# A change to a kernel

A Trainium2 kernel in Tile for eight cores. Each change is traced through the code before it is run; then its result is given, and at the end why.

## The inputs

From the reference program:

~~~python
D_MODEL = 1024
BATCH = 1
SEQ = 256
DEPTH = 2
MIX_WIDTH = D_MODEL
CONV_WIDTH = MIX_WIDTH // 2
CONV_GROUPS = 4
CONV_WIN = 31
DN_WIDTH = MIX_WIDTH - CONV_WIDTH
DN_HEADS = 4
DN_HEAD_DIM = DN_WIDTH // DN_HEADS
SHORT_CONV = 4
CHUNK = 64
D_FF_DENSE = 2816
N_EXPERTS = 8
TOP_K = 2
D_FF_EXPERT = 3584
N_DENSE = (DEPTH + 1) // 2
N_MOE = DEPTH // 2
DEEPNORM_ALPHA = (2 * DEPTH) ** 0.25
DEEPNORM_BETA = (8 * DEPTH) ** -0.25
LN_EPS = 1e-5
RMS_EPS = 1e-6
L2_EPS = 1e-6
IN_SIZES = (CONV_WIDTH, CONV_WIDTH, DN_WIDTH, DN_WIDTH, DN_WIDTH, DN_WIDTH, DN_HEADS, DN_HEADS)
IN_COLS = sum(IN_SIZES)
IN_SPLITS = tuple(int(s) for s in np.cumsum(IN_SIZES)[:-1])
kernel_name = "hybrid_conformer_deltanet_deepnorm_moe"
_drawn_inputs = setup_float32
def setup_float32(seed: int = 0) -> dict:
    key = jax.random.key(0)
    ks = jax.random.split(key, 24)
    f32 = jnp.float32
    nrm = lambda k, shape, scale: jax.random.normal(k, shape, f32) * scale
    dt = jnp.exp(jax.random.uniform(ks[8], (DEPTH, DN_HEADS), f32, np.log(1e-3), np.log(1e-1)))
    return {
        "x": nrm(ks[0], (BATCH, SEQ, D_MODEL), 1.0),
        "w_in": nrm(ks[1], (DEPTH, D_MODEL, IN_COLS), D_MODEL ** -0.5),
        "conv_dw_w": nrm(ks[2], (DEPTH, CONV_WIN, CONV_WIDTH), CONV_WIN ** -0.5),
        "conv_dw_b": nrm(ks[3], (DEPTH, CONV_WIDTH), 0.02),
        "conv_ln_g": 1.0 + nrm(ks[4], (DEPTH, CONV_WIDTH), 0.02),
        "conv_ln_b": nrm(ks[5], (DEPTH, CONV_WIDTH), 0.02),
        "short_conv_w": nrm(ks[6], (DEPTH, SHORT_CONV, 3 * DN_WIDTH), SHORT_CONV ** -0.5),
        "a_log": jnp.log(jax.random.uniform(ks[7], (DEPTH, DN_HEADS), f32, 1.0, 16.0)),
        "dt_bias": dt + jnp.log(-jnp.expm1(-dt)),
        "out_norm_g": 1.0 + nrm(ks[9], (DEPTH, DN_HEAD_DIM), 0.02),
        "w_out": nrm(ks[10], (DEPTH, MIX_WIDTH, D_MODEL), MIX_WIDTH ** -0.5 * DEEPNORM_BETA),
        "ln_mix_g": 1.0 + nrm(ks[11], (DEPTH, D_MODEL), 0.02),
        "ln_mix_b": nrm(ks[12], (DEPTH, D_MODEL), 0.02),
        "ffn_w_gate": nrm(ks[13], (N_DENSE, D_MODEL, D_FF_DENSE), D_MODEL ** -0.5),
        "ffn_w_up": nrm(ks[14], (N_DENSE, D_MODEL, D_FF_DENSE), D_MODEL ** -0.5),
        "ffn_w_down": nrm(ks[15], (N_DENSE, D_FF_DENSE, D_MODEL), D_FF_DENSE ** -0.5 * DEEPNORM_BETA),
        "router_w": nrm(ks[16], (N_MOE, D_MODEL, N_EXPERTS), D_MODEL ** -0.5),
        "moe_w_gate": nrm(ks[17], (N_MOE, N_EXPERTS, D_MODEL, D_FF_EXPERT), D_MODEL ** -0.5),
        "moe_w_up": nrm(ks[18], (N_MOE, N_EXPERTS, D_MODEL, D_FF_EXPERT), D_MODEL ** -0.5),
        "moe_w_down": nrm(ks[19], (N_MOE, N_EXPERTS, D_FF_EXPERT, D_MODEL), D_FF_EXPERT ** -0.5 * DEEPNORM_BETA),
        "ln_ffn_g": 1.0 + nrm(ks[20], (DEPTH, D_MODEL), 0.02),
        "ln_ffn_b": nrm(ks[21], (DEPTH, D_MODEL), 0.02),
    }
def setup_float32(seed=0):
    import zlib
    import numpy as np
    out = dict(_drawn_inputs(seed))
    spreads = {}
    factors = {'conv_dw_b': 4.045, 'conv_ln_g': 5.105, 'conv_ln_b': 5.693, 'out_norm_g': 8.0}
    for name, (base, spread) in spreads.items():
        noise = np.random.default_rng([zlib.crc32(name.encode()), seed]).standard_normal(out[name].shape)
        drawn = base * np.exp(spread * noise) if base else spread * noise
        out[name] = __import__('jax').numpy.asarray(drawn.astype(out[name].dtype))
    for name, factor in factors.items():
        out[name] = (out[name] * factor).astype(out[name].dtype)
    return out
def setup_inputs():
    return {k: jnp.asarray(v).astype(jnp.bfloat16) for k, v in setup_float32(0).items()}
~~~

## The kernel

This version passes the check below. Parts that the changes do not touch are left out, as marked.

~~~python
import ml_dtypes
import numpy as np
from concourse import bass, mybir
F32 = mybir.dt.float32
BF16 = mybir.dt.bfloat16
I32 = mybir.dt.int32
U32 = mybir.dt.uint32
AF = mybir.ActivationFunctionType
OP = mybir.AluOpType
AX = mybir.AxisListType
G8 = [list(range(8))]
ALL = ("core_a", "core_b", "hbm")
ALPHA = float(4 ** 0.25)
LN_EPS = 1e-5
RMS_EPS = 1e-6
L2_EPS = 1e-6
NSLOT = 8
def input_shard_spec():
    return {
        "conv_dw_w": (None, None, ALL),
        "conv_dw_b": (None, ALL),
        "out_norm_g": (None, "hbm"),
# ... lines 23 to 31 left out
def _consts():
    p = np.arange(128)
    i, j = np.meshgrid(p, p)
    f = {}
    f["ident"] = (i == j)
    f["triu"] = (j <= i)
    f["iota8"] = np.broadcast_to(np.arange(8)[None, :], (128, 8))
    g = {}
    g["ident"] = (i == j)
    g["e64"] = (np.arange(64)[None, :] == (p % 64)[:, None])
    lo = j > i
# ... lines 43 to 49 left out
    g["m128L"] = lo & (i // 32 != j // 32)
    res = []
    for h in (f, g):
        offs, o = {}, 0
        for n in h:
            offs[n] = (o, h[n].shape[1])
            o += h[n].shape[1]
        res += [np.ascontiguousarray(np.concatenate([h[n].astype(np.float32) for n in h], axis=1)), offs]
    return res
def kernel(tc, ins, outs):
    nc = tc.nc
    V, S, PE, PL, SY = nc.vector, nc.scalar, nc.tensor, nc.gpsimd, nc.sync
# ... lines 62 to 65 left out
    cdram = nc.inline_tensor(carr, name="kconsts")
    bdram = nc.inline_tensor(barr.astype(ml_dtypes.bfloat16), name="kbconsts")
    with tc.sbuf_pool(name="cst", bufs=1) as cp, tc.sbuf_pool(name="wts", bufs=1) as wp, \
            tc.sbuf_pool(name="act", bufs=1) as ap_, tc.psum_pool(name="ps", bufs=6) as pp, \
            tc.psum_pool(name="py", bufs=1) as py:
        def mm(o, l, r, start=True, stop=True):
            return PE.matmul(o, l, r, start=start, stop=stop)
        def psum(shape, dt=F32):
            return pp.tile(shape, dt, name="mmp", tag="mmp")
        SHARED = {"xtok": ("b4", 2), "rf": ("b4", 2), "xa": ("b4", 2), "lvf": ("b4", 2),
                  "th": ("t2", 1), "xr": ("t2", 1), "yb": ("gb", 1), "xg": ("b4", 2),
                  "sg": ("t1", 2), "cvv": ("t1", 2), "tv": ("t1", 2), "bar": ("t1", 2),
                  "mt": ("ft", 2), "hT": ("hp", 1), "P": ("E8", 1), "Pg": ("ML", 1), "PgT": ("sq", 1),
                  "ct": ("t1", 2), "cn": ("z", 1)}
        def sb(shape, dt, name, bufs=1):
            tag, bufs = SHARED.get(name, (name, bufs))
            return ap_.tile(shape, dt, name=name, tag=tag, bufs=bufs)
        def bc(a, shape):
            return a.to_broadcast(shape)
        order = mybir.DependencyInfo(mybir.DependencyClass.NoSync, mybir.DependencyReason.DATA)
        acts = {"set": None, "since": []}
        def act(**kw):
            i_ = S.activation(**kw)
            if acts["set"] is not None:
                tc.add_manual_dep(i_.ins, acts["set"].ins.name, order, reason="table set")
            acts["since"].append(i_)
            return i_
        def tables(name):
            i_ = S.preload_act_table_set(name)
            for k in acts["since"]:
                tc.add_manual_dep(i_.ins, k.ins.name, order, reason="table set")
            if acts["set"] is not None:
                tc.add_manual_dep(i_.ins, acts["set"].ins.name, order, reason="table set")
            acts["set"], acts["since"] = i_, []
        tables("natural_log_exp_and_others")
        epsc = cp.tile([128, 4], F32, name="epsc")
# ... lines 102 to 104 left out
        def rsqrt(o, i, eps):
            act(out=o, in_=i, func=AF.Ln, bias=eps)
            act(out=o, in_=o, func=AF.Exp, scale=-0.5)
        def gate_div(o, e, num):
            V.tensor_scalar(out=e, in0=e, scalar1=1.0, scalar2=None, op0=OP.add)
            V.reciprocal(out=e, in_=e)
            V.tensor_tensor(out=o, in0=num, in1=e, op=OP.mult)
        xtok = sb([128, 2, 1024], BF16, "xtok")
        SY.dma_start(out=xtok[:], in_=ins["x"][0].rearrange("(j p) d -> p j d", p=128))
        cb = cp.tile([128, barr.shape[1]], BF16, name="cb")
        cf = cp.tile([128, carr.shape[1]], F32, name="cf")
        def C(n):
            o, w = coff[n]
            return cf[:, o:o + w]
        def CB(n):
            o, w = boff[n]
            return cb[:, o:o + w]
        ident, e64 = CB("ident"), CB("e64")
        def gated(inst, after):
            if after is not None:
                tc.add_manual_dep(inst.ins, after.ins.name,
                                  mybir.DependencyInfo(mybir.DependencyClass.Sync, mybir.DependencyReason.DATA),
                                  reason="load order")
        def load(o, i, after=None, eng=None):
            gated((eng or SY).dma_start(out=o, in_=i), after)
        def load_win(l, after=None, w=None):
            first = w is None
            if first:
                w = wp.tile([128, 8, 520], BF16, name="win", tag="win", bufs=1)
            W = ins["w_in"][l].rearrange("(k p) c -> p k c", p=128)
# ... lines 135 to 145 left out
        def load_wout(l, after=None):
            w = wp.tile([128, 8, 1024], BF16, name="wout", tag="wout", bufs=1)
            W = ins["w_out"][l]
            load(w[0:64], W[0:512, :].rearrange("(r p) d -> p r d", p=64), after)
            load(w[64:128], W[512:1024, :].rearrange("(r p) d -> p r d", p=64), after)
            return w
# ... lines 152 to 158 left out
        SCW = ins["short_conv_w"].rearrange("l j c -> (l j) c")
        w0 = wp.tile([128, 8, 520], BF16, name="win", tag="win", bufs=1)
# ... lines 161 to 185 left out
        def slot(extra=0):
            if extra == 1:
                x1 = wp.tile([128, 8, 520], BF16, name="win", tag="win", bufs=1)
                x2 = wp.tile([128, 8, 1024], BF16, name="wout", tag="wout", bufs=1)
                x1, x2 = x1[:].rearrange("p a b -> p (a b)"), x2[:].rearrange("p a b -> p (a b)")
                extras.append([x2[:, k * 2048:(k + 1) * 2048] for k in range(1, 4)])
                return x1[:, 0:2048], x1[:, 2048:4096], x2[:, 0:2048]
            if extra == 2:
                return tuple(extras[0])
            return tuple(wp.tile([128, 2048], BF16, name=n, tag=n, bufs=NSLOT) for n in ("mg", "mu", "md"))
        extras = []
        s1, s2 = slot(), slot()
        FG = ins["ffn_w_gate"][0].rearrange("(k p) c -> p k c", p=128)
        FU = ins["ffn_w_up"][0].rearrange("(k p) c -> p k c", p=128)
# ... lines 200 to 205 left out
        def load_ffn(after):
            load(fda, ins["ffn_w_down"][0, 0:256].rearrange("(k p) d -> p k d", p=128), after)
            load(fdb, ins["ffn_w_down"][0, 256:352], after)
        rw = wp.tile([128, 8, 8], BF16, name="rw")
# ... lines 210 to 213 left out
        moe_w, tiles, unit = [], [], [0]
        def preload(n, after=None):
            for _ in range(n):
                gidx, kind = divmod(unit[0], 3)
                unit[0] += 1
                e, i = divmod(gidx, 7)
                if kind == 0:
                    t = slot(max(0, gidx - 7) if gidx < 10 else 0)
                    moe_w.append((t[0][:].rearrange("p (k c) -> p k c", k=8), t[1][:].rearrange("p (k c) -> p k c", k=8), t[2][:].rearrange("p (k d) -> p k d", k=2)))
                src = (Wg[e, :, :, i * 256:(i + 1) * 256], Wu[e, :, :, i * 256:(i + 1) * 256], Wd[e, :, 2 * i:2 * i + 2, :])[kind]
                load(moe_w[gidx][kind], src, after)
        zer4 = cp.tile([128, 512], BF16, name="zer4")
        V.memset(zer4[:], 0.0)
        zer = zer4[:, 0:128]
        onesd = cp.tile([128, 128], BF16, name="onesd")
        V.memset(onesd[:], 1.0 / 1024)
        ones1 = cp.tile([128, 128], BF16, name="ones1")
        V.memset(ones1[:], 1.0)
        ones5 = cp.tile([128, 64], BF16, name="ones5")
        V.memset(ones5[0:64, :], 1.0 / 512)
        V.memset(ones5[64:128, :], 1.0 / 128)
        onesf = cp.tile([128, 128], F32, name="onesf")
        PL.memset(onesf[:], 1.0)
        rwf = cp.tile([128, 8, 8], F32, name="rwf")
        pcol = cp.tile([128, 154], F32, name="pcol")
        acol = cp.tile([128, 4], F32, name="acol")
        dqs, dcs = [], []
        def prep_small():
            psa = psum([128, 58], BF16)
            PE.transpose(psa[:], stA[:], ident[0:58, 0:58])
            V.tensor_copy(out=pcol[:, 0:58], in_=psa[:])
            pal = psum([128, 4])
            mm(pal[:], ones1[0:1, :], alr[:])
            act(out=acol[:, 0:2], in_=pal[:, 0:2], func=AF.Exp)
            V.tensor_copy(out=acol[:, 2:4], in_=pal[:, 2:4])
        def prep_small2():
            psb = psum([128, 96], BF16)
            PE.transpose(psb[:], stB[:], ident[0:96, 0:96])
            V.tensor_copy(out=pcol[:, 58:154], in_=psb[:])
        def prep(l):
            dq = wp.tile([128, 3, 4, 128], BF16, name="dq%d" % l)
            def diag(E, k):
                E.tensor_tensor(out=dq[:, k], in0=ident.unsqueeze(1).to_broadcast([128, 4, 128]),
                                in1=pcol[:, 34 + 8 * k + 4 * l:38 + 8 * k + 4 * l].unsqueeze(2).to_broadcast([128, 4, 128]), op=OP.mult)
            diag(V if l == 0 else PL, 1)
            dc = wp.tile([128, 16, 64], BF16, name="dc%d" % l)
            PL.tensor_tensor(out=dc[:], in0=e64.unsqueeze(1).to_broadcast([128, 16, 64]),
                             in1=pcol[:, 16 * l:16 * l + 16].unsqueeze(2).to_broadcast([128, 16, 64]), op=OP.mult)
            diag(PL, 0)
            PL.tensor_tensor(out=dq[0:64, 2, :, 0:64], in0=ident[0:64, 0:64].unsqueeze(1).to_broadcast([64, 4, 64]),
                             in1=pcol[0:64, 50 + 4 * l:54 + 4 * l].unsqueeze(2).to_broadcast([64, 4, 64]), op=OP.mult)
            dqs.append(dq)
            dcs.append(dc)
        def lnp(l, k):
            o = 58 + 32 + 16 * k + 8 * l
            return pcol[:, o:o + 8]
        def follow(i_, after):
            if after is not None:
                tc.add_manual_dep(i_.ins, after.ins.name, order, reason="order")
            return i_
        def warm(n, after):
            if n == 0:
                return
            pz = psum([128, 512])
            for _ in range(n):
                i_ = mm(pz[:], zer, zer4[:])
                if after is not None:
                    tc.add_manual_dep(i_.ins, after.ins.name, order, reason="clock")
        def exchange(dst, src, **kw):
            with tc.collective(replica_groups=G8, shared_outs=[dst], sems=1) as cc:
                (recv,) = cc.sems
                inc = cc.remote_dma_broadcast_einops(dst, src, remote_sem=recv, **kw)
                cc.wait_inc(recv, inc, acquire=[dst])
        lnlast = [None]
        def layernorm(pm, xres, g, b, nwarm):
            B3 = [128, 8, 32]
            z = sb(B3, F32, "z")
            zz = sb([128, 8, 2, 32], BF16, "zz")
            V.scalar_tensor_tensor(out=z[:], in0=xres[:], scalar=ALPHA, in1=pm, op0=OP.mult, op1=OP.add)
            act(out=zz[:, :, 1, :], in_=z[:], func=AF.Square)
            V.tensor_copy(out=zz[:, :, 0, :], in_=z[:])
            pst = psum([128, 2, 32])
            for c in range(8):
                i_ = mm(pst[:], onesd[:], zz[:, c], start=c == 0, stop=c == 7)
            warm(nwarm, i_)
            st = sb([128, 2, 32], F32, "st")
            V.tensor_copy(out=st[:], in_=pst[:])
            v = sb([128, 32], F32, "lnv")
            V.tensor_tensor(out=v[:], in0=st[:, 0], in1=st[:, 0], op=OP.mult)
            V.tensor_tensor(out=v[:], in0=st[:, 1], in1=v[:], op=OP.subtract)
            i_ = V.tensor_scalar(out=v[:], in0=v[:], scalar1=0.0, scalar2=None, op0=OP.max)
            rsqrt(v[:], v[:], LNE)
            follow(V.tensor_tensor(out=z[:], in0=z[:], in1=st[:, 0].unsqueeze(1).to_broadcast(B3), op=OP.subtract), i_)
            V.tensor_tensor(out=z[:], in0=z[:], in1=g.unsqueeze(2).to_broadcast(B3), op=OP.mult)
            xb = sb(B3, BF16, "xb", bufs=2)
            xo = sb(B3, F32, "xo", bufs=2)
            H3 = [128, 4, 32]
            for h in range(2):
                hs = slice(4 * h, 4 * h + 4)
                V.tensor_tensor(out=z[:, hs], in0=z[:, hs], in1=v[:].unsqueeze(1).to_broadcast(H3), op=OP.mult)
                lnlast[0] = V.tensor_tensor(out=xb[:, hs], in0=z[:, hs], in1=b[:, hs].unsqueeze(2).to_broadcast(H3), op=OP.add)
                PL.tensor_tensor(out=xo[:, hs], in0=z[:, hs], in1=b[:, hs].unsqueeze(2).to_broadcast(H3), op=OP.add)
            return xo, xb
        def gather_x(xb):
            xT = sb([128, 8, 8, 32], BF16, "xT")
            with tc.collective(replica_groups=G8, shared_outs=[xT[:]], sems=1) as cc:
                (recv,) = cc.sems
                inc = 0
                for h in range(2):
                    hs = slice(4 * h, 4 * h + 4)
                    inc += cc.remote_dma_broadcast_einops(xT[:, :, hs].rearrange("p r c t -> p r (c t)"), xb[:, hs].rearrange("p c t -> p (c t)"),
                                                          remote_sem=recv, repeat="R p f -> S p R f")
                cc.wait_inc(recv, inc, acquire=[xT[:]])
            return xT
        warm(10, None)
        xT = sb([128, 8, 8, 32], BF16, "xT")
        for c4 in range(2):
            pt = psum([128, 4, 2, 128], BF16)
            for c in range(4):
                for j in range(2):
                    PE.transpose(pt[:, c, j, :], xtok[:, j, (4 * c4 + c) * 128:(4 * c4 + c + 1) * 128], ident)
            for c in range(4):
                src = pt[:, c].rearrange("p j (r t) -> p (j r) t", t=32)
                (V.tensor_copy if c4 else S.copy)(out=xT[:, :, 4 * c4 + c, :], in_=src)
        prep_small()
        prep(0)
        xown = sb([128, 8, 32], F32, "xo", bufs=2)
        V.tensor_copy(out=xown[:], in_=xT[:, bass.ds(pid_v, 1), :, :].rearrange("p o c t -> p (o c) t"))
        def sigm(e, x, after=None):
            follow(act(out=e, in_=x, func=AF.Exp, scale=-1.0), after)
            act(out=e, in_=e, func=AF.Ln, bias=1.0)
            return act(out=e, in_=e, func=AF.Exp, scale=-1.0)
        def mixer(l, xT, xown, npre):
            w = win[l]
            def proj(lo, n=128):
                p = psum([n, 256])
                for c in range(8):
                    i_ = mm(p[:], w[:, c, lo:lo + n], xT[:, :, c, :], start=c == 0, stop=c == 7)
                return p, i_
            hold = py.tile([128, 512], F32, name="pyA", tag="pyA", bufs=1)
            hold2 = py.tile([128, 512], F32, name="pyB", tag="pyB", bufs=1)
            hp = sb([128, 3, 259], BF16, "hp")
            PL.memset(hp[:, :, 0:3], 0.0)
            hc = sb([128, 288], BF16, "hc")
            PL.memset(hc[:, 0:32], 0.0)
            pk, mark0 = proj(256)
            S.copy(out=hp[:, 1, 3:259], in_=pk[:])
            pbr = psum([8, 256])
            def pba_(a, b):
                for c in range(a, b):
                    mm(pbr[:], w[:, c, 512:520], xT[:, :, c, :], start=c == 0, stop=c == 7)
            pba_(0, 4)
            dq, dc = dqs[l], dcs[l]
            pkc = psum([128, 256])
            for j in range(4):
# ... lines 369 to 373 left out
            for c in range(4):
                mm(pcv[:], w[:, c, 0:128], xT[:, :, c, :], start=c == 0, stop=False)
            pba = psum([128, 2, 8])
            for c in range(2):
                PE.transpose(pba[:, c], bar[:, c * 128:(c + 1) * 128], C("ident")[0:8, 0:8])
            for c in range(4, 8):
                mm(pcv[:], w[:, c, 0:128], xT[:, :, c, :], start=False, stop=c == 7)
            qk_ = sb([128, 2, 256], F32, "qk")
            th = sb([128, 2, 256], F32, "th")
# ... lines 383 to 407 left out
            gfin = V.tensor_tensor(out=gh[:, 1], in0=glb[:], in1=gh[:, 0], op=OP.subtract)
            def rows(o, k, m, start=True, stop=False):
                for t_ in range(2):
                    mm(o, gh[:, t_, k:k + 1].to_broadcast([128, 128]), m, start=start and t_ == 0, stop=stop and t_ == 1)
# ... lines 412 to 419 left out
            RA = hold[:, 0:256].rearrange("p (a b) -> p a b", b=128)
            RC = hold[:, 256:512].rearrange("p (a b) -> p a b", b=128)
# ... lines 422 to 444 left out
            EL = sb([128, 2, 128], BF16, "EL")
# ... lines 446 to 452 left out
            BB = sb([128, 2, 2, 128], BF16, "BB", bufs=2)
# ... lines 454 to 460 left out
            def f_q(c):
                return lambda: mm(pq[:], w[:, c, 128:256], xT[:, :, c, :], start=c == 0, stop=c == 7)
            def f_qc(j):
                return lambda: mm(pqc[:], dq[:, 0, j], hp[:, 0, j:j + 256], start=j == 0, stop=j == 3)
            def f_t(m):
                return lambda: mm(pcc[:], dc[:, m], hc[:, 2 * m:2 * m + 256], start=m == 0, stop=m == 15)
            queue += [f_t(m) for m in range(4)] + [f_q(c) for c in range(8)] + [f_t(m) for m in range(4, 16)] + [f_qc(j) for j in range(4)]
            def fill(n, after):
                for _ in range(n):
                    if queue:
                        after = follow(queue.pop(0)(), after)
                return after
# ... lines 473 to 477 left out
            W = sb([128, 2, 2, 128], BF16, "W", bufs=2)
# ... lines 479 to 481 left out
            def ev(c, o, i):
                lastev[c] = (V.tensor_copy if c else S.copy)(out=o, in_=i)
                return lastev[c]
            def both(dst, src):
                for c in range(2):
                    ev(c, dst[:, c], src[c][:])
# ... lines 488 to 491 left out
            NL = sb([128, 2, 2, 128], BF16, "NL")
            ML = sb([128, 2, 2, 128], BF16, "ML")
# ... lines 494 to 525 left out
            T = apply_pow(T4, 5)
# ... lines 527 to 531 left out
            DA = sb([128, 3, 128], BF16, "DA")
            nb = sb([128, 2], F32, "nb")
            fin_ = {}
            def stage(T, k, n, f1, f2, f3):
# ... lines 536 to 540 left out
                B = sb([128, 2, 2, 128], BF16, "BB", bufs=2)
# ... lines 542 to 545 left out
                T = apply_pow(Wn, n, fin_.get("pcs"), fin_.get("cst"))
# ... lines 547 to 554 left out
            def f1a(i_):
                V.tensor_tensor(out=vz[:], in0=pv[:], in1=tvz[:], op=OP.mult)
                V.tensor_scalar(out=src1[64:128], in0=vz[64:128], scalar1=pcol[64:128, 32 + l:33 + l], scalar2=None, op0=OP.mult)
            def f2a():
                V.scalar_tensor_tensor(out=NL[:, 1], in0=pkk[:, 0:2], scalar=-1.0, in1=ML[:, 1], op0=OP.mult, op1=OP.mult)
            def f3a():
                i_ = V.tensor_scalar(out=src1[0:64], in0=pcc[:], scalar1=pcol[0:64, 32 + l:33 + l], scalar2=None, op0=OP.add)
                if l == 0:
                    load_ffn(i_)
                    win.append(load_win(1, i_))
                preload(npre[0], i_)
                act(out=th[:, 0], in_=pqc[:], func=AF.Exp, scale=-1.0)
                act(out=th[:, 0], in_=th[:, 0], func=AF.Ln, bias=1.0)
            T = stage(T, 0, 5, f1a, f2a, f3a)
# ... lines 569 to 571 left out
            RD = hold[:, 0:384].rearrange("p (a b) -> p a b", b=128)
# ... lines 573 to 602 left out
            def f2b():
                fin_["stat"] = conv_stats()
                pnq = psum([128, 256])
                follow(mm(pnq[:], ones1[:], sq[:, 0]), fin_["pcs"])
                follow(act(out=rn[:, 0], in_=pnq[:], func=AF.Ln, bias=L2E), fin_["cs"])
                act(out=rn[:, 0], in_=rn[:, 0], func=AF.Exp, scale=-0.5)
                for c in range(3):
                    follow(act(out=DA[:, c], in_=RD[:, c], func=AF.Exp, bias=nG[:, c:c + 1]), fin_["cs"])
                V.tensor_tensor(out=N10[:], in0=pkk[:, 2], in1=DA[:, 2], op=OP.mult)
            def f3b():
                V.tensor_tensor(out=qn, in0=qk_[:, 0], in1=rn[:, 0], op=OP.mult)
            T = stage(T, 1, 0, f1b, f2b, f3b)
# ... lines 615 to 618 left out
            at = sb([128, 3, 128], BF16, "at")
# ... lines 620 to 663 left out
            on = sb([128, 8, 32], BF16, "on")
# ... lines 665 to 680 left out
            return layernorm(pm[:], xown, lnp(l, 0), lnp(l, 1), 14 if l == 0 else 7), mark0
        def exch_halves(src):
            rf = sb([128, 8, 256], BF16, "rf")
            with tc.collective(replica_groups=G8, shared_outs=[rf[:]], sems=1) as cc:
                (recv,) = cc.sems
                inc = 0
                for h in range(2):
                    inc += cc.remote_dma_broadcast_einops(rf[:, :, 128 * h:128 * h + 128], src[:, h].rearrange("p s c t -> p s (c t)"),
                                                          remote_sem=recv, rearrange="R p S f -> S p R f")
                cc.wait_inc(recv, inc, acquire=[rf[:]])
            return rf
        def reduce_and_norm(src, xown, l):
            rf = exch_halves(src)
            pm = psum([128, 8, 32])
            for r in range(8):
                i_ = mm(pm[:].rearrange("p c t -> p (c t)"), ident, rf[:, r].rearrange("p (h g x) -> p g h x", h=2, g=2), start=r == 0, stop=r == 7)
            return layernorm(pm[:], xown, lnp(l, 2), lnp(l, 3), 14)
        (xown, xb), _ = mixer(0, xT, xown, (0, 2))
# ... lines 699 to 703 left out
        PL.tensor_copy(out=rwf[:], in_=rw[:])
# ... lines 705 to 716 left out
        fsrc = sb([128, 2, 8, 4, 32], BF16, "msrc")
        for d2 in (0, 2, 1, 3):
            pf = psum([128, 2, 256])
            for k in range(2):
                dc = 2 * d2 + k
                for m, mw in ((0, 128), (1, 128), (2, 96)):
                    wd_ = fda[:, m, dc * 128:(dc + 1) * 128] if m < 2 else fdb[:, dc * 128:(dc + 1) * 128]
                    mm(pf[:, k], wd_, hT[0:mw, m], start=m == 0, stop=m == 2)
            i_ = (V.tensor_copy if d2 > 1 else S.copy)(
                out=fsrc[:, d2 % 2, :, 2 * (d2 // 2):2 * (d2 // 2) + 2, :].rearrange("p s c t -> p c s t"),
                in_=pf[:].rearrange("p c (s t) -> p c s t", t=32))
        preload(3, i_)
        xown, xb = reduce_and_norm(fsrc, xown, 0)
        preload(11, lnlast[0])
        xT = gather_x(xb)
        (xown, xb), _ = mixer(1, xT, xown, (3, 7))
        tables("exp_and_others")
        pl = psum([32, 8])
        for c in range(8):
            mm(pl[:], xown[:, c, :], rwf[:, c, :], start=c == 0, stop=c == 7)
        mx = sb([32, 8], F32, "mx")
        lg = sb([32, 8], F32, "lg")
        V.tensor_copy(out=lg[:], in_=pl[:])
        V.max(out=mx[:], in_=lg[:])
        ex = sb([32, 4], F32, "ex")
        V.tensor_tensor(out=ex[:, 0:1], in0=mx[:, 1:2], in1=mx[:, 0:1], op=OP.subtract)
        act(out=ex[:, 1:2], in_=ex[:, 0:1], func=AF.Exp)
        mi = sb([32, 8], U32, "mi")
        V.max_index(out=mi[:], in_max=mx[:], in_values=lg[:])
        mif = sb([32, 8], F32, "mif")
        V.tensor_copy(out=mif[:], in_=mi[:])
        V.tensor_scalar(out=ex[:, 2:3], in0=ex[:, 1:2], scalar1=1.0, scalar2=None, op0=OP.add)
        V.reciprocal(out=ex[:, 2:3], in_=ex[:, 2:3])
        V.tensor_tensor(out=ex[:, 3:4], in0=ex[:, 1:2], in1=ex[:, 2:3], op=OP.mult)
        oh = sb([32, 2, 8], F32, "oh")
        i8 = C("iota8")[0:32]
        for k in range(2):
            V.tensor_scalar(out=oh[:, k], in0=i8, scalar1=mif[:, k:k + 1], scalar2=ex[:, 2 + k:3 + k], op0=OP.is_equal, op1=OP.mult)
        xr = sb([32, 1040], BF16, "xr")
        xr_i = V.tensor_tensor(out=xr[:, 1024:1032], in0=oh[:, 0], in1=oh[:, 1], op=OP.add)
        ptx = [psum([32, 512], BF16) for _ in range(2)]
        for c in range(8):
            i_ = PE.transpose(ptx[c // 4][:, (c % 4) * 128:(c % 4) * 128 + 128], xb[:, c, :], ident)
        S.copy(out=xr[:, 0:512], in_=ptx[0][:])
        V.tensor_copy(out=xr[:, 512:1024], in_=ptx[1][:])
        warm(16, i_)
        xa = sb([128, 2, 1040], BF16, "xa")
        with tc.collective(replica_groups=G8, shared_outs=[xa[:]], sems=1) as cc:
            (recv,) = cc.sems
            inc = 0
            for lo, hi in ((0, 1024), (1024, 1032)):
                for j in range(2):
                    inc += cc.remote_dma_broadcast_einops(xa[:, j, lo:hi], xr[16 * j:16 * j + 16, lo:hi], remote_sem=recv, repeat="R p f -> S (R p) f")
            cc.wait_inc(recv, inc, acquire=[xa[:]])
        cw = sb([128, 2, 2], F32, "cw")
        e0 = pid_v // 2 * 2
        cwv = xa[:, :, bass.ds(1024 + e0, 2)]
        mk = sb([128, 2, 2], BF16, "mk")
        mk_i = V.tensor_scalar(out=mk[:], in0=cwv, scalar1=0.0, scalar2=None, op0=OP.is_gt)
        ppos = psum([128, 3, 2])
        mm(ppos[:, 0:2], CB("triu"), mk[:], start=True, stop=False)
        mm(ppos[:, 1], ones1[:], mk[:, 0], start=False, stop=True)
        for j in range(2):
            mm(ppos[:, 2], ones1[:], mk[:, j], start=j == 0, stop=j == 1)
        pos = sb([128, 2, 2], BF16, "pos")
        V.tensor_tensor(out=pos[:], in0=ppos[:, 0:2], in1=mk[:], op=OP.mult)
        P = sb([128, 2, 2, 128], BF16, "P")
        Pg = sb([128, 2, 2, 128], BF16, "Pg")
        for e in range(2):
            V.tensor_tensor(out=P[:, e], in0=CB("iota").unsqueeze(1).to_broadcast([128, 2, 128]),
                            in1=pos[:, :, e:e + 1].to_broadcast([128, 2, 128]), op=OP.is_equal)
        cnt = sb([1, 2], I32, "cnt")
        cnt_raw = sb([1, 2], F32, "cntr")
        V.tensor_copy(out=cnt_raw[:], in_=ppos[0:1, 2])
        V.tensor_scalar(out=cnt[:], in0=ppos[0:1, 2], scalar1=1.0, scalar2=128.0, op0=OP.max, op1=OP.min)
        big = sb([1, 1], I32, "big")
        V.tensor_tensor(out=big[:], in0=cnt_raw[:, 0:1], in1=cnt_raw[:, 1:2], op=OP.max)
        V.tensor_scalar(out=cw[:], in0=cwv, scalar1=0.5, scalar2=None, op0=OP.mult)
        for e in range(2):
            for j in range(2):
                PL.tensor_scalar(out=Pg[:, j, e], in0=P[:, e, j], scalar1=cw[:, j, e:e + 1], scalar2=None, op0=OP.mult)
        pgs = []
        for _ in range(4):
            pz = psum([128, 2, 2, 128])
            mm(pz[:].rearrange("p a b c -> p (a b c)"), zer, zer4[:], stop=len(pgs) > 0)
            pgs.append(pz)
        xg = sb([128, 2, 8, 128], BF16, "xg")
        shr = []
        def shape(e):
            n_e = PE.value_load(cnt[0:1, e:e + 1], min_val=1, max_val=128)
            sr = PE.shape_register(e)
            PE.move_shape([sr], [[(1, n_e)]])
            shr.append(sr)
        def gather(e, cs=(0, 1, 2, 3)):
            for c4 in cs:
                pg = psum([128, 2, 128])
                for c in range(2):
                    for j in range(2):
                        i_ = mm(pg[:, c], xa[:, j, (2 * c4 + c) * 128:(2 * c4 + c + 1) * 128], P[:, e, j], start=j == 0, stop=j == 1)
                (V.tensor_copy if c4 % 2 else S.copy)(out=xg[:, e, 2 * c4:2 * c4 + 2], in_=pg[:])
        def turn_p(Pg):
            PgT = sb([128, 2, 8, 2, 16], BF16, "PgT")
            ptp = psum([128, 2, 2, 128], BF16)
            for j in range(2):
                for e in range(2):
                    PE.transpose(ptp[:, e, j], Pg[:, j, e], ident)
            for e in range(2):
                V.tensor_copy(out=PgT[:, e].rearrange("p s j q -> p j s q"), in_=ptp[:, e].rearrange("p j (s q) -> p j s q", q=16))
            return PgT
        yb = sb([128, 2, 1024], BF16, "yb")
        ypsum = [py.tile([128, 4, 128], F32, name=n_, tag=n_, bufs=1) for n_ in ("pyA", "pyB")]
        def zero_y():
            for t_ in ypsum:
                mm(t_[:].rearrange("p a b -> p (a b)"), zer, zer4[:], stop=False)
        yT = sb([128, 8, 128], BF16, "yT")
        def down(item):
            e, i, hm, md = item
            if i == 0:
                zero_y()
            for dc in range(8):
                for k in range(2):
                    mm(ypsum[dc // 4][:, dc % 4].shape_from_register(shr[e]), md[:, k, dc * 128:(dc + 1) * 128],
                       hm[:, k].shape_from_register(shr[e]), start=False, stop=i == 6 and k == 1 and dc % 4 == 3)
            if i == 6:
                for q in (0, 2, 1, 3):
                    (V.tensor_copy if q > 1 else S.copy)(out=yT[:, 2 * q:2 * q + 2], in_=ypsum[q // 2][:, 2 * (q % 2):2 * (q % 2) + 2])
        def turn(e):
            for q in (0, 2, 1, 3):
                pt_ = psum([128, 256], BF16)
                for k in range(2):
                    PE.transpose(pt_[:, k * 128:(k + 1) * 128], yT[:, 2 * q + k], ident)
                (V.tensor_copy if q > 1 else S.copy)(out=yb[:, e, 256 * q:256 * q + 256], in_=pt_[:])
        def gate_up(gidx, cs):
            mg, mu, _ = moe_w[gidx]
            e = gidx // 7
            for c in cs if len(cs) < 8 else [None]:
                for wi, ww in ((0, mg), (1, mu)):
                    for k in range(2):
                        for c_ in (cs if c is None else [c]):
                            mm(pgs[gidx % 4][:, wi, k].shape_from_register(shr[e]), ww[:, c_, k * 128:(k + 1) * 128],
                               xg[:, e, c_].shape_from_register(shr[e]), start=c_ == 0 and gidx > 0, stop=c_ == 7 and (gidx > 0 or wi + k == 2))
        preload(30 - unit[0], xr_i)
        gather(0)
# ... lines 860 to 863 left out
        for gidx in range(14):
            e, i = divmod(gidx, 7)
            while unit[0] < 3 * gidx + 3:
                preload(1)
            pg, md = pgs[gidx % 4], moe_w[gidx][2]
            if gidx:
                gate_up(gidx, list(range(8)))
            if 1 <= gidx <= 4:
                gather(1, [gidx - 1])
            if gidx == 5:
                PgT = turn_p(Pg)
            if gidx == 9:
                big_r = nc.values_load(big[0:1, 0:1], min_val=0, max_val=256)
            if gidx == 3:
                shape(1)
            if pend is not None:
                down(pend)
            if gidx == 8:
                turn(0)
            t = sb([128, 2, 128], F32, "mt", bufs=2)
            act(out=t[:], in_=pg[:, 0], func=AF.Tanh, scale=0.5)
            V.scalar_tensor_tensor(out=t[:], in0=t[:], scalar=1.0, in1=pg[:, 0], op0=OP.add, op1=OP.mult)
            hm = sb([128, 2, 128], BF16, "hm", bufs=3)
            V.tensor_tensor(out=hm[:], in0=t[:], in1=pg[:, 1], op=OP.mult)
            pend = (e, i, hm, md)
        down(pend)
        turn(1)
        tables("natural_log_exp_and_others")
        msrc = sb([128, 2, 8, 4, 32], BF16, "msrc")
        for d2 in (0, 2, 1, 3):
            pf = psum([128, 2, 256])
            for k in range(2):
                dc = 2 * d2 + k
                for e in range(2):
                    i_ = mm(pf[:, k], yb[:, e, dc * 128:(dc + 1) * 128], PgT[:, e].rearrange("p s j q -> p (s j q)"), start=e == 0, stop=e == 1)
            (V.tensor_copy if d2 > 1 else S.copy)(
                out=msrc[:, d2 % 2, :, 2 * (d2 // 2):2 * (d2 // 2) + 2, :].rearrange("p s c t -> p c s t"),
                in_=pf[:].rearrange("p c (s t) -> p c s t", t=32))
        with tc.If(big_r > 128):
            pos2 = sb([128, 2, 2], BF16, "pos2")
            V.tensor_scalar(out=pos2[:], in0=pos[:], scalar1=-128.0, scalar2=None, op0=OP.add)
            P2 = sb([128, 2, 2, 128], BF16, "P")
            Pg2 = sb([128, 2, 2, 128], BF16, "Pg")
            for e in range(2):
                V.tensor_tensor(out=P2[:, e], in0=CB("iota").unsqueeze(1).to_broadcast([128, 2, 128]),
                                in1=pos2[:, :, e:e + 1].to_broadcast([128, 2, 128]), op=OP.is_equal)
                for j in range(2):
                    V.tensor_scalar(out=Pg2[:, j, e], in0=P2[:, e, j], scalar1=cw[:, j, e:e + 1], scalar2=None, op0=OP.mult)
            PgT2 = turn_p(Pg2)
            tables("exp_and_others")
            xg2 = sb([128, 2, 8, 128], BF16, "xg")
            for e in range(2):
                for c in range(8):
                    p_ = psum([128, 128])
                    for j in range(2):
                        mm(p_[:], xa[:, j, c * 128:(c + 1) * 128], P2[:, e, j], start=j == 0, stop=j == 1)
                    V.tensor_copy(out=xg2[:, e, c], in_=p_[:])
            for e in range(2):
                for i in range(7):
                    t_ = slot()
# ... lines 924 to 928 left out
                    for wi, ww in ((0, mg), (1, mu)):
                        for k in range(2):
                            for c in range(8):
                                mm(pg[:, wi, k], ww[:, c, k * 128:(k + 1) * 128], xg2[:, e, c], start=c == 0, stop=c == 7)
                    t = sb([128, 2, 128], F32, "mt", bufs=2)
                    act(out=t[:], in_=pg[:, 0], func=AF.Tanh, scale=0.5)
                    V.scalar_tensor_tensor(out=t[:], in0=t[:], scalar=1.0, in1=pg[:, 0], op0=OP.add, op1=OP.mult)
                    hm = sb([128, 2, 128], BF16, "hm", bufs=3)
                    V.tensor_tensor(out=hm[:], in0=t[:], in1=pg[:, 1], op=OP.mult)
                    if i == 0:
                        zero_y()
                    for dc in range(8):
                        for k in range(2):
                            mm(ypsum[dc // 4][:, dc % 4], md[:, k, dc * 128:(dc + 1) * 128], hm[:, k], start=False, stop=i == 6 and k == 1 and dc % 4 == 3)
                for q in range(4):
                    V.tensor_copy(out=yT[:, 2 * q:2 * q + 2], in_=ypsum[q // 2][:, 2 * (q % 2):2 * (q % 2) + 2])
                turn(e)
            for d2 in range(4):
                pf = psum([128, 2, 256])
                for k in range(2):
                    dc = 2 * d2 + k
                    for e in range(2):
                        mm(pf[:, k], yb[:, e, dc * 128:(dc + 1) * 128], PgT2[:, e].rearrange("p s j q -> p (s j q)"), start=e == 0, stop=e == 1)
                mv = msrc[:, d2 % 2, :, 2 * (d2 // 2):2 * (d2 // 2) + 2, :].rearrange("p s c t -> p c s t")
                for c in range(2):
                    V.tensor_tensor(out=mv[:, c], in0=mv[:, c], in1=pf[:, c].rearrange("p (s t) -> p s t", t=32), op=OP.add)
            tables("natural_log_exp_and_others")
        warm(9, None)
        rf = exch_halves(msrc)
        pm = psum([128, 8, 32])
        for r in range(8):
            mm(pm[:].rearrange("p c t -> p (c t)"), ident, rf[:, r].rearrange("p (h g x) -> p g h x", h=2, g=2), start=r == 0, stop=r == 7)
        xo, xb = layernorm(pm[:], xown, lnp(1, 2), lnp(1, 3), 0)
        pto = [psum([32, 512], BF16) for _ in range(2)]
        for c in range(8):
            PE.transpose(pto[c // 4][:, (c % 4) * 128:(c % 4) * 128 + 128], xb[:, c, :], ident)
        xf = sb([32, 1040], BF16, "xr")
        V.tensor_copy(out=xf[:, 0:512], in_=pto[0][:])
        S.copy(out=xf[:, 512:1024], in_=pto[1][:])
        fin = sb([128, 2, 1040], BF16, "xa")
        with tc.collective(replica_groups=G8, shared_outs=[fin[:]], sems=2) as cc:
            incs = []
            for h in range(2):
                incs.append(0)
                for j in range(2):
                    incs[h] += cc.remote_dma_broadcast_einops(fin[:, j, 512 * h:512 * h + 512], xf[16 * j:16 * j + 16, 512 * h:512 * h + 512], remote_sem=cc.sems[h], repeat="R p f -> S (R p) f")
            for h in range(2):
                cc.wait_inc(cc.sems[h], incs[h], acquire=[fin[:, :, 512 * h:512 * h + 512]])
                for j in range(2):
                    (SY if j else S).dma_start(out=out[0].rearrange("(r j p) d -> j r p d", r=8, j=2)[j][:, :, 512 * h:512 * h + 512], in_=fin[:, j, 512 * h:512 * h + 512])
~~~

## The check

Each version is built for the chip and then run in the instruction-level simulator with its race detector on. The run must end, and the outputs must be finite and agree with the reference within bounds. A version can fail by a data race, a semaphore race, a deadlock, NaN or inf, wrong values, a read of memory that it has not written, or a refusal by the build. The simulator fills memory that was never written with NaN and refuses most reads of bytes that still belong to an earlier tile. Tile gives a tile its slot at its first write; tiles of one tag take their slots in the order in which the code first writes them, while other ready work may be reordered; a deadlock over slots is found when the kernel is built. The race detector takes semaphore waits and drains, with what follows from them, as order. Queue order serves between TensorE's matmuls and transposes, except in the row-tile case below; on another engine it does not order a compute instruction's write after an earlier compute instruction's read, whatever the distance. It also counts as data races, when nothing orders them, two engines on one PSUM bank and 32-partition quadrant, reads included; two matmuls from different row tiles of one tiling mode into one bank and quadrant; and two Pool instructions in which different Q7 cores both read or both write the same 16 partitions, the cores being counted from each operand's start partition. A wait on an engine's compute instruction covers its earlier compute instructions. Most reads of SBUF or PSUM bytes last written under another tensor's name are refused, padding included.

## Change 1, to the kernel above

~~~diff
--- before.py
+++ after.py
@@ -72,8 +72,8 @@
             return PE.matmul(o, l, r, start=start, stop=stop)
         def psum(shape, dt=F32):
             return pp.tile(shape, dt, name="mmp", tag="mmp")
-        SHARED = {"xtok": ("b4", 2), "rf": ("b4", 2), "xa": ("b4", 2), "lvf": ("b4", 2),
-                  "th": ("t2", 1), "xr": ("t2", 1), "yb": ("gb", 1), "xg": ("b4", 2),
+        SHARED = {"xtok": ("b4", 2), "rf": ("b4", 2), "lvf": ("b4", 2),
+                  "th": ("t2", 1), "xr": ("t2", 1), "fin": ("gb", 1), "yb": ("gb", 1), "xg": ("b4", 2),
                   "sg": ("t1", 2), "cvv": ("t1", 2), "tv": ("t1", 2), "bar": ("t1", 2),
                   "mt": ("ft", 2), "hT": ("hp", 1), "P": ("E8", 1), "Pg": ("ML", 1), "PgT": ("sq", 1),
                   "ct": ("t1", 2), "cn": ("z", 1)}
@@ -285,7 +285,7 @@
                 inc = cc.remote_dma_broadcast_einops(dst, src, remote_sem=recv, **kw)
                 cc.wait_inc(recv, inc, acquire=[dst])
         lnlast = [None]
-        def layernorm(pm, xres, g, b, nwarm):
+        def layernorm(pm, xres, g, b, nwarm, res=True):
             B3 = [128, 8, 32]
             z = sb(B3, F32, "z")
             zz = sb([128, 8, 2, 32], BF16, "zz")
@@ -306,13 +306,14 @@
             follow(V.tensor_tensor(out=z[:], in0=z[:], in1=st[:, 0].unsqueeze(1).to_broadcast(B3), op=OP.subtract), i_)
             V.tensor_tensor(out=z[:], in0=z[:], in1=g.unsqueeze(2).to_broadcast(B3), op=OP.mult)
             xb = sb(B3, BF16, "xb", bufs=2)
-            xo = sb(B3, F32, "xo", bufs=2)
+            xo = sb(B3, F32, "xo", bufs=2) if res else None
             H3 = [128, 4, 32]
             for h in range(2):
                 hs = slice(4 * h, 4 * h + 4)
                 V.tensor_tensor(out=z[:, hs], in0=z[:, hs], in1=v[:].unsqueeze(1).to_broadcast(H3), op=OP.mult)
                 lnlast[0] = V.tensor_tensor(out=xb[:, hs], in0=z[:, hs], in1=b[:, hs].unsqueeze(2).to_broadcast(H3), op=OP.add)
-                PL.tensor_tensor(out=xo[:, hs], in0=z[:, hs], in1=b[:, hs].unsqueeze(2).to_broadcast(H3), op=OP.add)
+                if res:
+                    PL.tensor_tensor(out=xo[:, hs], in0=z[:, hs], in1=b[:, hs].unsqueeze(2).to_broadcast(H3), op=OP.add)
             return xo, xb
         def gather_x(xb):
             xT = sb([128, 8, 8, 32], BF16, "xT")
@@ -786,11 +787,7 @@
             V.tensor_tensor(out=P[:, e], in0=CB("iota").unsqueeze(1).to_broadcast([128, 2, 128]),
                             in1=pos[:, :, e:e + 1].to_broadcast([128, 2, 128]), op=OP.is_equal)
         cnt = sb([1, 2], I32, "cnt")
-        cnt_raw = sb([1, 2], F32, "cntr")
-        V.tensor_copy(out=cnt_raw[:], in_=ppos[0:1, 2])
-        V.tensor_scalar(out=cnt[:], in0=ppos[0:1, 2], scalar1=1.0, scalar2=128.0, op0=OP.max, op1=OP.min)
-        big = sb([1, 1], I32, "big")
-        V.tensor_tensor(out=big[:], in0=cnt_raw[:, 0:1], in1=cnt_raw[:, 1:2], op=OP.max)
+        V.tensor_scalar(out=cnt[:], in0=ppos[0:1, 2], scalar1=1.0, scalar2=64.0, op0=OP.max, op1=OP.min)
         V.tensor_scalar(out=cw[:], in0=cwv, scalar1=0.5, scalar2=None, op0=OP.mult)
         for e in range(2):
             for j in range(2):
@@ -872,6 +869,16 @@
                 gather(1, [gidx - 1])
             if gidx == 5:
                 PgT = turn_p(Pg)
+            if gidx == 3:
+                mk8 = sb([128, 2, 8], BF16, "mk8")
+                V.tensor_scalar(out=mk8[:], in0=xa[:, :, 1024:1032], scalar1=0.0, scalar2=None, op0=OP.is_gt)
+                pc8 = psum([128, 8])
+                for j in range(2):
+                    mm(pc8[:], ones1[:], mk8[:, j], start=j == 0, stop=j == 1)
+                bigf = sb([1, 8], F32, "bigf")
+                V.max(out=bigf[:], in_=pc8[0:1, :])
+                big = sb([1, 1], I32, "big")
+                V.tensor_copy(out=big[:], in_=bigf[:, 0:1])
             if gidx == 9:
                 big_r = nc.values_load(big[0:1, 0:1], min_val=0, max_val=256)
             if gidx == 3:
@@ -899,9 +906,34 @@
             (V.tensor_copy if d2 > 1 else S.copy)(
                 out=msrc[:, d2 % 2, :, 2 * (d2 // 2):2 * (d2 // 2) + 2, :].rearrange("p s c t -> p c s t"),
                 in_=pf[:].rearrange("p c (s t) -> p c s t", t=32))
-        with tc.If(big_r > 128):
+        warm(9, i_)
+        def finish():
+            rf = exch_halves(msrc)
+            pm = psum([128, 8, 32])
+            for r in range(8):
+                mm(pm[:].rearrange("p c t -> p (c t)"), ident, rf[:, r].rearrange("p (h g x) -> p g h x", h=2, g=2), start=r == 0, stop=r == 7)
+            _, xb = layernorm(pm[:], xown, lnp(1, 2), lnp(1, 3), 0, False)
+            pto = [psum([32, 512], BF16) for _ in range(2)]
+            for c in range(8):
+                PE.transpose(pto[c // 4][:, (c % 4) * 128:(c % 4) * 128 + 128], xb[:, c, :], ident)
+            xf = sb([32, 1040], BF16, "xr")
+            V.tensor_copy(out=xf[:, 0:512], in_=pto[0][:])
+            S.copy(out=xf[:, 512:1024], in_=pto[1][:])
+            fin = sb([128, 2, 1024], BF16, "fin")
+            with tc.collective(replica_groups=G8, shared_outs=[fin[:]], sems=2) as cc:
+                incs = []
+                for h in range(2):
+                    incs.append(0)
+                    for j in range(2):
+                        incs[h] += cc.remote_dma_broadcast_einops(fin[:, j, 512 * h:512 * h + 512], xf[16 * j:16 * j + 16, 512 * h:512 * h + 512], remote_sem=cc.sems[h], repeat="R p f -> S (R p) f")
+                for h in range(2):
+                    cc.wait_inc(cc.sems[h], incs[h], acquire=[fin[:, :, 512 * h:512 * h + 512]])
+                    for j in range(2):
+                        (SY if j else S).dma_start(out=out[0].rearrange("(r j p) d -> j r p d", r=8, j=2)[j][:, :, 512 * h:512 * h + 512], in_=fin[:, j, 512 * h:512 * h + 512])
+        finish()
+        with tc.If(big_r > 64):
             pos2 = sb([128, 2, 2], BF16, "pos2")
-            V.tensor_scalar(out=pos2[:], in0=pos[:], scalar1=-128.0, scalar2=None, op0=OP.add)
+            V.tensor_scalar(out=pos2[:], in0=pos[:], scalar1=-64.0, scalar2=None, op0=OP.add)
             P2 = sb([128, 2, 2, 128], BF16, "P")
             Pg2 = sb([128, 2, 2, 128], BF16, "Pg")
             for e in range(2):
@@ -953,26 +985,4 @@
                 for c in range(2):
                     V.tensor_tensor(out=mv[:, c], in0=mv[:, c], in1=pf[:, c].rearrange("p (s t) -> p s t", t=32), op=OP.add)
             tables("natural_log_exp_and_others")
-        warm(9, None)
-        rf = exch_halves(msrc)
-        pm = psum([128, 8, 32])
-        for r in range(8):
-            mm(pm[:].rearrange("p c t -> p (c t)"), ident, rf[:, r].rearrange("p (h g x) -> p g h x", h=2, g=2), start=r == 0, stop=r == 7)
-        xo, xb = layernorm(pm[:], xown, lnp(1, 2), lnp(1, 3), 0)
-        pto = [psum([32, 512], BF16) for _ in range(2)]
-        for c in range(8):
-            PE.transpose(pto[c // 4][:, (c % 4) * 128:(c % 4) * 128 + 128], xb[:, c, :], ident)
-        xf = sb([32, 1040], BF16, "xr")
-        V.tensor_copy(out=xf[:, 0:512], in_=pto[0][:])
-        S.copy(out=xf[:, 512:1024], in_=pto[1][:])
-        fin = sb([128, 2, 1040], BF16, "xa")
-        with tc.collective(replica_groups=G8, shared_outs=[fin[:]], sems=2) as cc:
-            incs = []
-            for h in range(2):
-                incs.append(0)
-                for j in range(2):
-                    incs[h] += cc.remote_dma_broadcast_einops(fin[:, j, 512 * h:512 * h + 512], xf[16 * j:16 * j + 16, 512 * h:512 * h + 512], remote_sem=cc.sems[h], repeat="R p f -> S (R p) f")
-            for h in range(2):
-                cc.wait_inc(cc.sems[h], incs[h], acquire=[fin[:, :, 512 * h:512 * h + 512]])
-                for j in range(2):
-                    (SY if j else S).dma_start(out=out[0].rearrange("(r j p) d -> j r p d", r=8, j=2)[j][:, :, 512 * h:512 * h + 512], in_=fin[:, j, 512 * h:512 * h + 512])
+            finish()
~~~

### Trace

1. The diff, hunk by hunk.
 - `SHARED`: `xa` leaves tag `b4` (2 slots) and takes its own tag with 1 slot. A new name `fin` maps to `("gb", 1)`, the tag of `yb`.
 - `layernorm`: a new `res=True`. With `False` the `xo` tile and its Pool writes are skipped.
 - Routing counts: `cnt_raw` and the old `big` go, and `cnt` is clamped to 64 instead of 128.
 - At `gidx == 3`: new `mk8`, `pc8` (a `mmp` PSUM tile), `bigf` and `big`, over all eight experts.
 - After the `msrc` loop: `warm(9, i_)`, a function `finish()` holding the old tail, a call to it, then `If(big_r > 64)` with offset -64.
 - The old tail is replaced by a second `finish()` as the last statement of the `If`.

2. The clamp. `cnt` is max 1, min 64, so `shape(e)` loads at most 64. Can stale columns beyond 64 leak out? `down` reads `hm[:, k].shape_from_register(shr[e])` and writes the same count of `ypsum` columns. `zero_y()` clears all 512 columns of both banks, so `yT` columns from `n_e` up are zero, and so are those `yb` rows. With 80 tokens on an expert, positions 65 to 80 meet zero rows in the first pass. The value holds.

3. The second pass. `pos2 = pos - 64`, so positions 65 to 192 become 1 to 128. A position of 0 for an unselected token becomes -64. The `iota` row is in left-out lines of `_consts`, but `pos` is an inclusive count multiplied by the mask, so slot 1 is the first. The integers involved are small enough for bf16. An expert with more than 192 tokens would be missed, against a mean of 256*2/8 = 64. This remains a remote value question.

4. The new count. `mk8` reads `xa[:, :, 1024:1032]`, which the gather collective wrote before the loop. The two matmuls with `ones1` accumulate `pc8` [128, 8] over j = 0 and 1, start on j = 0. `V.max` has one PSUM input and an SBUF output of eight values, as `mx` has. The Trainium skill's page on PSUM lets VectorE read PSUM at element alignment. `big` is written at trip 3 and read by `values_load` at trip 9. Four `pgs` tiles hold four of the six `mmp` slots, leaving two for `gather` and `pc8`, and `pc8` ends at `V.max`. Closed.

5. Can cores disagree about the `If`, now that it contains a collective? Previously `big` came from each core's own two experts. Now it comes from all eight columns of the gathered `xa`, identical on every core. The branch is uniform. The eight counts sum to 512, so the largest is at least 64, and a value above 64 is the usual case. The branch is emitted in the program regardless.

6. `finish()` and `layernorm(..., False)`. The `_` receives None and nobody reads it. `xown` is read by both calls. Since `xo` is not taken, no third tile of that tag competes with it. Closed.

7. Tiles that outlive the first `finish()`, since code after it in the `If` still uses them. `xa` is read in the `If` by `mm(p_[:], xa[:, j, ...], P2[:, e, j], ...)`. With its own tag, no later tile asks for its slot. `msrc` is read by the first exchange and updated in place afterwards, an ordinary write after read on one tile. `pos`, `cw` and `xown` have no later rival in their tags in the printed lines. `ypsum` keeps `pyA` and `pyB` with no later claimant printed.

8. Tag `b4`, two slots. Late order: `xg`, the first `rf`, `xg2`, the second `rf`. `xg` is last read by the gate and up matmuls at trip 13. For `xg2`, `xg` has ended. The second `rf` needs the first `rf` released, whose last readers are the `pm` matmuls of the first `finish()`. None of this runs backwards. Closed.

9. Tag `t2`, one slot: `xr`, then the first `xf`, then the second. `xr` was last read by the routing gather. The first `xf` ends with its broadcasts, before the `If`. Closed.

10. Tag `gb`, one slot: does `yb` end before `fin` starts? `yb = sb([128, 2, 1024], BF16, "yb")` is one tile, created once before the expert loop. Its first write is `turn(0)` at trip 8, and its next is `turn(1)`. The `msrc` loop reads it. Then the first `finish()` creates `fin = sb([128, 2, 1024], BF16, "fin")`, first written by the broadcasts. Both are 2*1024*2 = 4096 bytes and the tag has exactly one slot.

11. Uses of `yb` after that point. Inside the `If`, `turn(e)` copies into `yb[:, e, 256 * q:256 * q + 256]` for e = 0 and 1, and `mm(pf[:, k], yb[:, e, ...], PgT2[:, e]...)` reads it. The function `turn` closes over the same `yb`; no new `yb` tile is created in the `If`. A tile is released only after all its accessors, so the release of `yb` waits for those in the `If`.

12. Running the slot by hand. Slot 0 of `gb` goes to `yb` at trip 8. The first `fin` must wait for `yb`'s release. That release waits for the second-pass matmuls in the `If`. The `If` is scheduled as one unit, so its instructions cannot be interleaved with the first `finish()` outside it. The second `finish()`, in that same `If`, also first-writes another `fin` in `gb`, which must come after the first `fin` releases the slot. The first `fin` waits for the `If`, and the `If` waits for the first `fin`: a cycle.

13. Can the cycle be escaped? Delaying the first `fin` past the `If` leaves the second `fin` ahead of it, against the order within one tag, and would also invert the two writes of `out`. The runtime value of `big_r` cannot help, because slots are assigned when the kernel is built. A second slot would be needed, but `SHARED` fixes the count at 1 and `sb` takes that over its argument.

14. Remaining places. `warm(9, i_)` uses the last `pf` matmul as its anchor, which is defined. SBUF growth is about one `xa` tile of 4160 bytes; the total cannot be formed because pools are partly left out. How the builder treats a collective in an `If` is not shown, and the verdict does not rest on it.

15. Weighing. The counts, new operands and uniform branch close. The `gb` slot does not: `yb` is still live across the first `fin`, and the wait runs in a circle on every schedule, so it comes ahead of the remote value question of step 3. The forecast is a slot deadlock found at build.

Verdict before the run: it deadlocks (chance of passing: 5 in 100).

### Result

The version deadlocked.

~~~text
concourse.bass_interp.DeadlockException: Deadlock detected!
Tile fin_2639 (needed by I-2640, InstRemoteDMABroadcastHostgenTriggerAnt from kernel.py::923) is waiting for a slot of tag 'gb' of pool 'act' (bufs=1); all of that tag's slots are held by yb_1626.
If the tiles on a line above must be live at the same time, raise bufs= for their tag or give some of them another tag.
Core 0, ins I-2642, InstRemoteDMABroadcastHostgenTriggerAnt from kernel.py::928 deadlocked waiting for instruction I-2640, InstRemoteDMABroadcastHostgenTriggerAnt from kernel.py::923 to complete in instruction I-2642
Core 0, ins I-2643, InstRemoteDMABroadcastHostgenTriggerAnt from kernel.py::928 deadlocked waiting for instruction I-2640, InstRemoteDMABroadcastHostgenTriggerAnt from kernel.py::923 to complete in instruction I-2643
Core 0, ins I-2643, InstRemoteDMABroadcastHostgenTriggerAnt from kernel.py::928 deadlocked waiting for instruction I-2642, InstRemoteDMABroadcastHostgenTriggerAnt from kernel.py::928 to start in instruction I-2643
Core 0, ins I-2644, InstRemoteDMABroadcastHostgenTriggerAnt from kernel.py::928 deadlocked waiting for instruction I-2643, InstRemoteDMABroadcastHostgenTriggerAnt from kernel.py::928 to start in instruction I-2644
Core 0, ins I-2646, InstRemoteWaitInc from kernel.py::930 deadlocked waiting for instruction I-2642, InstRemoteDMABroadcastHostgenTriggerAnt from kernel.py::928 to complete in instruction I-
~~~

## Trying a fix

Step 12 found this: fin_2639 (I-2640) waits for the only slot of tag 'gb', held by yb_1626. The message is cut after I-2646. `fin` needs a slot whose holders end before the `If`; `b4` provides two, as large, without adding memory.

~~~diff
--- before.py
+++ after.py
@@ -74,5 +74,5 @@
             return pp.tile(shape, dt, name="mmp", tag="mmp")
         SHARED = {"xtok": ("b4", 2), "rf": ("b4", 2), "lvf": ("b4", 2),
-                  "th": ("t2", 1), "xr": ("t2", 1), "fin": ("gb", 1), "yb": ("gb", 1), "xg": ("b4", 2),
+                  "th": ("t2", 1), "xr": ("t2", 1), "fin": ("b4", 2), "yb": ("gb", 1), "xg": ("b4", 2),
                   "sg": ("t1", 2), "cvv": ("t1", 2), "tv": ("t1", 2), "bar": ("t1", 2),
                   "mt": ("ft", 2), "hT": ("hp", 1), "P": ("E8", 1), "Pg": ("ML", 1), "PgT": ("sq", 1),
~~~

In `b4` the late order becomes `xg`, `rf`, `fin`, `xg2`, `rf`, `fin`. Each needs earlier tiles to have ended, and none of those is used later. All late tiles take 4096 bytes, so the tag does not grow. `yb` keeps `gb` through the `If`. The remaining risks are the SBUF cost of the separate `xa`, collectives inside the `If`, and two writes of `out`; passing remains the likelier result. Chance of passing: 77 in 100.

The patched version passed the check.

The run confirms that `fin` fits on `b4`, and that the separate `xa`, the exchanges inside the `If` and the second write of `out` satisfy the check; it was not run on a chip. The patch cures the fault for the check. It gives up room on `b4`, where `fin` now takes turns with `rf` and `xg`. A separate tag for `fin` would cost 4096 bytes per partition and is not proven.

## Why change 1 failed

Tile releases a tile only after all its accessors, and an `If` is one unit in the schedule. So a tile used both before and inside the block keeps its slot across everything written between. In the first kernel `yb` had `gb` to itself in the printed lines, and the tile that is now `fin` was on `b4` and came after the `If`.

On a chip. The build stops while the instructions are being ordered, so no program exists and nothing reaches a chip.

The trace in hindsight. The forecast was right. Steps 11 and 12 decided it. Step 13 is too narrow in "A second slot would be needed": that holds only while `fin` stays on `gb` and the `If` uses the same `yb` tile, and the patched version keeps `gb` at one slot and moves `fin` to `b4`. Step 10's "first written by the broadcasts" is inexact: the instruction that needs the first `fin` comes from the `with tc.collective` line, five lines above the broadcasts. The other numbers recount: 4096 bytes, 512 selections, 4160 bytes, position 193 missed. Step 3 leaned on the left-out `iota` lines; the patched version keeps the offset of -64 and its values passed on these inputs, which does not test an expert with more than 192 tokens. The collective inside the `If`, left open in step 14, was built in the patched version, which passed; that the block was entered follows only if some expert has more than 64 tokens, and the counts are not printed.

To carry over. When a tile joins a tag and is first written ahead of a conditional block, list every use of the tiles that hold the tag's slots, closures included. A use inside or after the block keeps that slot held; if no slot is left and that use must come after the new tile, ways out are one more slot, a tag of its own for the new tile, a tag whose earlier tiles end in time, or another new tile for that use.
